# A change to a kernel

A Trainium2 kernel in raw Bass. Each change is traced through the code before it is run; then its result is given, and at the end why.

## The inputs

From the reference program:

~~~python
D_MODEL = 1024
BATCH = 1
SEQ = 512
DEPTH = 1
GRID_W = 64
N_MEM = 256
RMS_EPS = 1e-6
NA_HEADS = 8
NA_HEAD_DIM = 64
NA_WIDTH = NA_HEADS * NA_HEAD_DIM
NA_WIN_R = 8
NA_WIN_C = 16
S5_GROUPS = 16
S5_GROUP_CH = 16
S5_WIDTH = S5_GROUPS * S5_GROUP_CH
S5_STATE = 64
S5_DT_MIN = 1e-3
S5_DT_MAX = 1e-1
XA_HEADS = 4
XA_HEAD_DIM = 64
XA_WIDTH = XA_HEADS * XA_HEAD_DIM
N_BRANCHES = 3
IN_COLS = 3 * NA_WIDTH + S5_WIDTH + XA_WIDTH + N_BRANCHES * D_MODEL
IN_SPLITS = (NA_WIDTH, 2 * NA_WIDTH, 3 * NA_WIDTH, 3 * NA_WIDTH + S5_WIDTH,
             3 * NA_WIDTH + S5_WIDTH + XA_WIDTH)
MOE_GROUPS = 4
MOE_EXPERTS_PER_GROUP = 4
MOE_EXPERTS = MOE_GROUPS * MOE_EXPERTS_PER_GROUP
MOE_TOP_K = 2
MOE_FF = 256
kernel_name = "hybrid_na_s5_memxattn_hmoe_encoder"
~~~

The reference program's inputs, by name, type and shape:

~~~text
x: float32 [1, 512, 1024]
mem: float32 [1, 256, 1024]
norm_mix: float32 [1, 1024]
norm_ffn: float32 [1, 1024]
norm_mem: float32 [1, 1024]
w_in: float32 [1, 1024, 5120]
b_gate: float32 [1, 3072]
na_rpb: float32 [1, 8, 15, 31]
s5_lam_re: float32 [1, 2, 16, 64]
s5_lam_im: float32 [1, 2, 16, 64]
s5_log_dt: float32 [1, 2, 16]
s5_b_re: float32 [1, 2, 16, 64, 16]
s5_b_im: float32 [1, 2, 16, 64, 16]
s5_c_re: float32 [1, 2, 16, 16, 64]
s5_c_im: float32 [1, 2, 16, 16, 64]
s5_d: float32 [1, 256]
s5_w_glu: float32 [1, 256, 512]
w_mem_kv: float32 [1, 1024, 512]
w_br_na: float32 [1, 512, 1024]
w_br_s5: float32 [1, 256, 1024]
w_br_xa: float32 [1, 256, 1024]
w_out: float32 [1, 1024, 1024]
moe_w_coarse: float32 [1, 1024, 4]
moe_b_coarse: float32 [1, 4]
moe_w_fine: float32 [1, 1024, 16]
moe_b_fine: float32 [1, 16]
moe_w_gate: float32 [1, 16, 1024, 256]
moe_w_up: float32 [1, 16, 1024, 256]
moe_w_down: float32 [1, 16, 256, 1024]
final_norm: float32 [1024]
~~~

## The kernel

This version passes the check below. Parts that the changes do not touch are left out, as marked.

~~~python
import math
from contextlib import ExitStack
import concourse.bass as bass
from concourse import mybir
F32, F32R, BF16, I32, U32 = (mybir.dt.float32, mybir.dt.float32r, mybir.dt.bfloat16, mybir.dt.int32,
                             mybir.dt.uint32)
ALU, ACT, AX = mybir.AluOpType, mybir.ActivationFunctionType, mybir.AxisListType
ADD, SUB, MUL = ALU.add, ALU.subtract, ALU.mult
P = 128
D = 1024
KD = D // P
SEQ, GW = 512, 64
ROWS = SEQ // GW
NT = SEQ // P
MEM = 256
NAH, XAH, HD = 8, 4, 64
NAW, S5W, XAW = NAH * HD, 256, XAH * HD
G5, CH5, ST5 = 16, 16, 64
T5 = 8
K5 = SEQ // T5
DP = 2 * G5 // 2
NE, NG4, FF = 16, 4, 256
CAP = P
EPS = 1e-6
RPB_R, RPB_C = 15, 31
WIN = 16
C_U, C_MEMK, C_MEMV, C_QX, C_Q, C_K, C_V, C_GLU = 0, 2, 4, 6, 8, 12, 16, 20
C_S5G, C_S5P, C_XAG, C_XAP, C_NAG, C_NAP, C_OUT = 21, 29, 31, 39, 41, 49, 53
NCH = 61
RAW, HL = 6, 2
UNITS = XAH * NT + NAH * NT
GATE_CHUNKS = [*range(C_S5G, C_S5P), *range(C_XAG, C_XAP), *range(C_NAG, C_NAP)]
# ... lines 33 to 57 left out
TILES = [t for c in range(NCH) for t in tiles_of(c)]
BY_DVE = ("gv", "s5p", "xap", "nap", "xat", "nat")
def taken(g):
    dve = TILES[g][0] in BY_DVE
    return dve, sum((t[0] in BY_DVE) == dve for t in TILES[:g + 1])
def unit(u):
    if u < XAH * NT:
        return False, u % XAH, u // XAH
    u -= XAH * NT
    return True, u % NAH, u // NAH
def window(i):
    lo, hi = max(0, P * i - 64), min(SEQ, P * i + 192)
    return lo, hi - lo, lo - (P * i - 64)
def key_chunks(i):
    lo, n, _ = window(i)
    out = []
    for w in (i, i + 1):
        a, b = max(0, P * w - 64), min(SEQ, P * w + 64)
        out.append((w, b - a, a - lo))
    return out
def build(nc, a, out):
    ctx = ExitStack()
    base = (nc.sbuf_base + 63) // 64 * 64
    def at(name, kb, cols, dt=F32):
        return nc.alloc_sbuf_tensor_at(name, [P, cols], dt, offset=base + int(kb * 1024))
    def v(t, off, *dims, p0=0, pn=P):
        first = t[p0:p0 + pn, 0:1]
        return bass.AP(tensor=first.tensor, offset=first.offset + off, ap=[first.ap[0]] + [list(d) for d in dims])
    sems = {}
    def sem(name):
        if name not in sems:
            sems[name] = ctx.enter_context(nc.semaphore(name))
        return sems[name]
    off = [0.0]
    def small(name, cols, dt=F32):
        t = at(name, off[0], cols, dt)
        off[0] += math.ceil(cols * (2 if dt == BF16 else 4) / 64) * 64 / 1024
        assert off[0] <= 10.5, (name, off[0])
        return t
# ... lines 97 to 103 left out
    bgh = small("bgh", 24)
    stat = small("stat", 64)
    s5s = small("s5s", 16 * 24)
    pw = small("pw", 2 * 9 * DP)
# ... lines 108 to 110 left out
    LR, LI, LDT, GMIX, GFFN, GMEM, BG, DS = 0, 16, 32, 48, 56, 64, 72, 96
    h_hi, h_lo = at("h_hi", 10.5, KD * SEQ, F32R), at("h_lo", 26.5, KD * SEQ, F32R)
    m_hi, m_lo = at("m_hi", 10.5, KD * SEQ, F32R), at("m_lo", 26.5, KD * SEQ, F32R)
    x_sb = at("x_sb", 42.5, NT * D)
    bat = at("bat", 42.5, 2 * DP * P)
    ca = at("ca", 42.5, 2 * DP * P)
# ... lines 117 to 163 left out
    HLK = [10.5, 26.5, 58.5]
# ... lines 165 to 189 left out
    bank = [ctx.enter_context(nc.psum_tensor(f"bank{i}", [P, 512], F32)) for i in range(8)]
    u_dram = nc.dram_tensor("u_scratch", (S5W, SEQ), F32, kind="Internal").ap()
    y_dram = nc.dram_tensor("y_scratch", (P, G5 * K5), F32, kind="Internal").ap()
    h2_dram = nc.dram_tensor("h2_scratch", (SEQ, D), F32, kind="Internal").ap()
    ye_dram = nc.dram_tensor("ye_scratch", (CAP * NE, D), F32, kind="Internal").ap()
    ya_dram = nc.dram_tensor("ya_scratch", (SEQ * NE, D), F32, kind="Internal").ap()
    tok_dram = nc.dram_tensor("tok_scratch", (SEQ * NE, 1), I32, kind="Internal").ap()
    w_in = a["w_in"][0]
    x_nat = a["x"][0].rearrange("(n p) d -> p n d", p=P)
    out_nat = out[0].rearrange("(n p) d -> p n d", p=P)
    def chunk_src(c):
        def cols(w, c0, n=P):
            return w[:, c0:c0 + n].rearrange("(k p) n -> p k n", p=P)
        if c < C_MEMK:
            return cols(w_in, 3 * NAW + P * c)
        if c < C_QX:
            return cols(a["w_mem_kv"][0], P * (c - C_MEMK))
        if c < C_Q:
            return cols(w_in, 3 * NAW + S5W + P * (c - C_QX))
        if c < C_GLU:
            return cols(w_in, P * (c - C_Q))
        if c == C_GLU:
            return cols(a["s5_w_glu"][0], 0, 512)
        g0 = 3 * NAW + S5W + XAW
        for first, branch in ((C_S5G, 1), (C_XAG, 2), (C_NAG, 0)):
            if first <= c < first + 8:
                return cols(w_in, g0 + D * branch + P * (c - first))
        if C_S5P <= c < C_XAG:
            return cols(a["w_br_s5"][0], 512 * (c - C_S5P), 512)
        if C_XAP <= c < C_NAG:
            return cols(a["w_br_xa"][0], 512 * (c - C_XAP), 512)
        if C_NAP <= c < C_OUT:
            return cols(a["w_br_na"][0], 256 * (c - C_NAP), 256)
        half, kp = divmod(c - C_OUT, 4)
        return a["w_out"][0][256 * kp:256 * kp + 256, 512 * half:512 * half + 512].rearrange(
            "(k p) n -> p k n", p=P)
    def unit_src(kind, e):
        one = slice(e, e + 1) if isinstance(e, int) else bass.ds(e, 1)
        if kind == 2:
            w = a["moe_w_down"][0][one].rearrange("o (k p) n -> p (o k) n", p=P)
            return [w[:, k:k + 1, :] for k in range(2)]
        return [a[w][0][one].rearrange("o (k p) n -> p (o k) n", p=P)[:, 4 * kind:4 * kind + 4, :]
                for w in ("moe_w_gate", "moe_w_up")]
    def unit_dst(kind, slot):
        if kind == 2:
            return [v(eraw, 2048 * slot + D * k, [D, 1], [1, D]) for k in range(2)]
        return [v(eraw, 2048 * slot + FF * j, [2 * FF, 4], [1, FF]) for j in range(2)]
    def counted(ins, name, n=1):
        return ins.then_inc(sem(name), n)
    def s5(i):
        return v(s5s, DP * i, [1, DP])
    def pcol(c, n=1):
        return v(prt, c, [1, n])
    def pv(b, off, *dims, p0=0, pn=P):
        return v(bank[b], off, *dims, p0=p0, pn=pn)
    def raw32(x):
        return x.bitcast(F32)
    def needed(eng):
        eng.wait_ge(sem("flag"), 1)
        return eng.value_load(flag[0:1, 0:1], min_val=0, max_val=1) > 0
    def newton(x, y, t, link):
        for _ in range(2):
            link(nc.vector.tensor_tensor(t, y, y, MUL))
            link(nc.vector.tensor_tensor(t, t, x, MUL))
            link(nc.vector.tensor_scalar(t, t, -0.5, 1.5, MUL, ADD))
            link(nc.vector.tensor_tensor(y, y, t, MUL))
    def wait_taken(eng, g):
        dve, n = taken(g)
        eng.wait_ge(sem("dve_took" if dve else "act_took"), n)
    def chunk_used(eng, c):
        if c < C_OUT:
            eng.wait_ge(sem("tile"), sum(len(tiles_of(i)) for i in range(c + 1)))
        else:
            eng.wait_ge(sem("out_k"), c - C_OUT + 1)
    def store_y(pool, e):
        pool.wait_ge(sem("y_a"), e + 1)
        pool.wait_ge(sem("y_d"), e + 1)
        pool.dma_start(ye_dram.rearrange("(s e) d -> s e d", e=NE)[0:P, e, :],
                       v(ysb, D * (e % 2), [1, D])).then_inc(sem(f"y_st{e % 2}"), 16)
    OUT_BANK = ((2, 3, 4, 5), (6, 7, 0, 1))
    g_of = {t: g for g, t in enumerate(TILES)}
    turned = [("mv", 0), ("mv", 1), ("v", 0), ("v", 1), ("v", 2), ("v", 3)]
    block = ctx.enter_context(nc.Block())
    @block.sync
    def _(sp):
        for n in range(NT):
            sp.dma_start(v(x_sb, D * n, [1, D]), x_nat[:, n, :]).then_inc(sem("x_in"), 16)
        def load(c):
            if c >= RAW:
                sp.wait_ge(sem("w_lo_done"), c - RAW + 1)
            src = chunk_src(c)
            k, n = src.shape[1], src.shape[2]
            sp.dma_start(v(raw, 1024 * (c % RAW), [n, k], [1, n]), src).then_inc(sem(f"w_in{c % RAW}"), 16)
        load(0)
        sp.dma_start(v(mem_sb, 0, [D, 2], [1, D]), a["mem"][0].rearrange("(n p) d -> p n d", p=P)).then_inc(
            sem("mem_in"), 16)
        for c in range(1, C_NAG):
            load(c)
        sp.wait_ge(sem("s5_y"), 2)
        sp.dma_start(v(x_sb, 0, [D, NT], [1, D]), x_nat).then_inc(sem("x_again"), 16)
        for c in range(C_NAG, NCH):
            load(c)
        def load_unit(kind, e, slot):
            for dst, src in zip(unit_dst(kind, slot), unit_src(kind, e)):
                sp.dma_start(dst, src).then_inc(sem(f"e_in{slot}"), 16)
        sp.wait_ge(sem("prod"), 24)
        load_unit(0, 0, 0)
        load_unit(1, 0, 1)
        def loads(e, slots, freed):
            for kind, ee, slot, f in ((0, e, slots[0], freed), (1, e, slots[1], freed + 1),
                                      (2, e - 1, slots[2], freed + 2)):
                sp.wait_ge(sem("e_lo_done"), f)
                load_unit(kind, ee, slot)
        load_unit(0, 1, 2)
        load_unit(1, 1, 3)
        load_unit(2, 0, 4)
        load_unit(0, 2, 5)
        sp.wait_ge(sem("e_lo_done"), 1)
        load_unit(1, 2, 0)
        sp.wait_ge(sem("e_lo_done"), 2)
        load_unit(2, 1, 1)
        with sp.Fori(0, 6) as i:
            loads(2 * i + 3, (2, 3, 4), 6 * i + 3)
            loads(2 * i + 4, (5, 0, 1), 6 * i + 6)
        loads(15, (2, 3, 4), 39)
        sp.wait_ge(sem("e_lo_done"), 42)
        load_unit(2, 15, 5)
        with sp.If(needed(sp)):
            with sp.Fori(0, 3) as j:
                with sp.Fori(0, NE) as e:
                    sp.wait_ge(sem("ov_idx"), 16 * (NE * j + e) + 16)
                    for kind in range(3):
                        for dst, src in zip(unit_dst(kind, kind), unit_src(kind, e)):
                            sp.dma_start(dst, src).then_inc(sem("ov_in"), 16)
        for n in range(NT):
            sp.wait_ge(sem("out_ready"), n + 1)
            sp.dma_start(out_nat[:, n, :], v(x_sb, D * n, [1, D])).then_inc(sem("out_done"), 16)
        sp.wait_ge(sem("out_done"), 16 * NT)
    @block.scalar
    def _(act):
        def rows(w, r, n):
            act.dma_start(v(prm, 0, [1, P], p0=r, pn=n), w).then_inc(sem("prm_in"), 16)
        rows(a["s5_lam_re"][0].rearrange("d (p g) n -> (d p) (g n)", g=2), LR, DP)
        rows(a["s5_lam_im"][0].rearrange("d (p g) n -> (d p) (g n)", g=2), LI, DP)
        rows(a["norm_mix"][0].rearrange("(k p) -> k p", p=P), GMIX, KD)
        rows(a["norm_ffn"][0].rearrange("(k p) -> k p", p=P), GFFN, KD)
        rows(a["norm_mem"][0].rearrange("(k p) -> k p", p=P), GMEM, KD)
        rows(a["b_gate"][0].rearrange("(k p) -> k p", p=P), BG, 3 * KD)
        rows(a["s5_d"][0].rearrange("(k p) -> k p", p=P), DS, 2)
        act.dma_start(v(stat, 60, [1, 2], p0=LDT, pn=DP),
                      a["s5_log_dt"][0].rearrange("d (p g) -> (d p) g", g=2)).then_inc(sem("prm_in"), 16)
        for ri, w in enumerate(("s5_c_re", "s5_c_im")):
            src = a[w][0].rearrange("d (h g) c n -> (g c) (d h) n", g=8)
            for twice in range(2):
                act.dma_start(v(cn, 512 * ri + 64 * twice, [P, 4], [1, 64]), src).then_inc(sem("c_in"), 16)
        for ri, w in enumerate(("s5_b_re", "s5_b_im")):
            act.dma_start(v(bb, 256 * ri, [CH5, DP], [1, CH5]),
                          a[w][0].rearrange("d (p g) n c -> (g n) (d p) c", g=2)).then_inc(sem("b_in"), 16)
        act.dma_start(v(lbias, 0, [1, 4]), a["moe_b_coarse"].partition_broadcast(P)).then_inc(sem("lb_in"), 16)
        act.dma_start(v(lbias, 4, [1, 16]), a["moe_b_fine"].partition_broadcast(P)).then_inc(sem("lb_in"), 16)
        def hi(c):
            act.wait_ge(sem(f"w_in{c % RAW}"), 16 * (c // RAW + 1))
            if c >= HL:
                chunk_used(act, c - HL)
            act.copy(v(w_hi, 1024 * (c % HL), [1, 1024]), v(raw, 1024 * (c % RAW), [1, 1024])).then_inc(
                sem("w_hi_done"), 1)
        act.wait_ge(sem("x_in"), 16 * NT)
        for n in range(NT):
            act.activation(v(squares, D * n, [1, D]), v(x_sb, D * n, [1, D]), ACT.Square, accum_out=v(stat, n, [1, 1]))
        act.wait_ge(sem("mem_in"), 16)
        for n in range(2):
            ins = act.activation(v(squares, D * (NT + n), [1, D]), v(mem_sb, D * n, [1, D]), ACT.Square,
                                 accum_out=v(stat, NT + n, [1, 1]))
        ins.then_inc(sem("squares"), 1)
        act.wait_ge(sem("means"), 1)
        act.activation(v(stat, 16, [1, 6]), v(stat, 8, [1, 6]), ACT.Sqrt).then_inc(sem("roots"), 1)
        hi(0)
        hi(1)
        act.wait_ge(sem("prt_ready"), 1)
        act.activation(s5(2), pcol(LDT, DP), ACT.Exp).then_inc(sem("s5_exp"), 1)
        act.wait_ge(sem("s5_arg"), 1)
        act.activation(s5(4), s5(3), ACT.Exp).then_inc(sem("s5_exp"), 1)
        act.activation(s5(5), s5(3), ACT.Exp, scale=float(T5)).then_inc(sem("s5_exp"), 1)
        act.wait_ge(sem("c_turned"), 2)
        for ri in range(2):
            for g2 in range(2):
                for h in range(4):
                    src = pv(2 + ri, P * h + 16 * g2, [32, 4], [1, 16], p0=64 * g2, pn=64)
                    for part, scale in ([(0, 1.0)] if ri == 0 else [(1, 1.0), (2, -1.0)]):
                        ins = act.mul(v(ct, 256 * part + 64 * h, [16, 4], [1, 16], p0=64 * g2, pn=64), src, scale)
            ins.then_inc(sem("ct_ready"), 1)
        act.wait_ge(sem("s5_arg"), 2)
        act.activation(v(s5s, 16 * 6, [1, 32]), v(s5s, 16 * 8, [1, 32]), ACT.Sin).then_inc(sem("s5_sin"), 1)
        def turn_hi(b):
            act.wait_ge(sem("turned"), b + 1)
            if b < KD:
                act.activation(v(h_hi, SEQ * b, [1, ROWS], [ROWS, GW]), pv(4 + b % 4, 0, [GW, ROWS], [1, GW]),
                               ACT.Identity, scale=pcol(GMIX + b)).then_inc(sem("turn_hi"), 1)
            else:
                act.activation(v(mm_hi, MEM * (b - KD), [1, MEM]), pv(4 + b % 4, 0, [1, MEM]),
                               ACT.Identity, scale=pcol(GMEM + b - KD)).then_inc(sem("turn_hi"), 1)
        for b in range(KD):
            turn_hi(b)
        def take(g):
            kind, m = TILES[g]
            if kind in ("xat", "nat"):
                act.wait_ge(sem("tile"), g + 1)
                dst = xa_hi if kind == "xat" else na_hi
                act.copy(v(dst, SEQ * m, [1, SEQ]), pv(g % 2, 0, [1, SEQ])).then_inc(sem("o_hi"), 1)
            if kind in BY_DVE:
                return
            act.wait_ge(sem("tile"), g + 1)
            if kind == "u":
                ins = act.copy(v(uT, SEQ * m, [64, 8], [8, 8], [1, 8]), pv(g % 2, 0, [8, 8], [1, 8], [64, 8]))
            elif kind == "mk":
                ins = act.copy(v(kmT, MEM * m, [1, MEM]), pv(g % 2, 0, [1, MEM]))
            elif kind in ("mv", "v"):
                j = turned.index((kind, m))
                if j >= 2:
                    act.wait_ge(sem("v_turned"), j - 1)
                else:
                    act.wait_ge(sem("tok_zero"), 16)
                n = MEM if kind == "mv" else SEQ
                ins = act.copy(v(vt, SEQ * (j % 2), [1, n]), pv(g % 2, 0, [1, n]))
            elif kind == "qx":
                ins = act.mul(v(qxT, SEQ * m, [1, SEQ]), pv(g % 2, 0, [1, SEQ]), HD ** -0.5)
            elif kind == "q":
                if m == 0:
# ... lines 418 to 433 left out
        def exp(u):
            na, h, i = unit(u)
            act.wait_ge(sem("smax"), u + 1)
            if u >= 3:
                act.wait_ge(sem("p_turned"), u - 2)
            n = window(i)[1] if na else MEM
            src = v(ssb, 256 * (u % 3), [1, n]) if na else pv(2 + u % 2, 0, [1, n])
            act.activation(v(pr, 256 * (u % 3), [1, n]), src, ACT.Exp, bias=v(soft, 8 * (u % 8) + 1, [1, 1]),
                           accum_out=v(soft, 8 * (u % 8) + 2, [1, 1])).then_inc(sem("exp"), 1)
# ... lines 443 to 454 left out
        def slot(s):
            if s < UNITS:
                exp(s)
            if 0 <= s - 2 < UNITS:
                take_p(s - 2)
# ... lines 460 to 476 left out
        def take_y():
            act.wait_ge(sem("s5_y"), 2)
            for g2 in range(2):
                ins = act.copy(v(ypk, 64 * g2, [P, 8], [1, 64]), pv(2 + g2, 0, [64, 8], [1, 64]))
            ins.then_inc(sem("y_took"), 1)
            act.wait_ge(sem("y_took"), 1)
            act.dma_start(y_dram, v(ypk, 0, [1, G5 * K5])).then_inc(sem("y_out"), 16)
        def load_y():
            act.wait_ge(sem("y_out"), 16)
            for g in range(G5):
                act.dma_start(v(yT, SEQ * (g // 8), [K5, T5], [1, K5], p0=16 * (g % 8), pn=16),
                              y_dram.rearrange("(t c) (g k) -> c t g k", c=16, k=K5)[:, :, g, :]).then_inc(
                                  sem("y_in"), 16)
        g = 0
        s = 0
        for c in range(C_OUT):
            if c in GATE_CHUNKS:
                for _ in range(2):
                    slot(s)
                    s += 1
            if c == C_NAP:
                for _ in range(4):
                    slot(s)
                    s += 1
            for _ in tiles_of(c):
                take(g)
                g += 1
            hi(c + 2) if c + 2 < NCH else None
            if c == 1:
                act.wait_ge(sem("act_took"), 2)
                act.dma_start(u_dram.rearrange("(m p) n -> p m n", p=P),
                              v(uT, 0, [SEQ, 2], [1, SEQ])).then_inc(sem("u_out"), 16)
                for b in range(KD, 2 * KD):
                    turn_hi(b)
            if c == 3:
                for q in range(4):
                    act.wait_ge(sem("flipped"), q + 1)
                    for h in range(2):
                        ins = act.copy(v(ez, 512 * q + 256 * h, [8, 32], [1, 8]),
                                       pv(4 + q % 2, 256 * h, [1, 32], [RPB_C, 8]))
                    ins.then_inc(sem("bias_ready"), 1)
            if c == 7:
                take_s5_matrices()
            if c == 15:
                take_y()
            if c == 16:
                load_y()
            if c == 18:
                act.wait_ge(sem("gelu_in"), 1)
                act.activation(v(glut, 0, [1, 2 * SEQ]), v(yT, 0, [1, 2 * SEQ]), ACT.Tanh,
                               scale=math.sqrt(2 / math.pi)).then_inc(sem("gelu_t"), 1)
        for k in range(KD):
            act.wait_ge(sem("prod"), 2 * KD + k + 1)
            act.mul(v(m_hi, SEQ * k, [1, GW], [GW, ROWS]), v(merged, SEQ * k, [ROWS, GW], [1, ROWS]), 0.5).then_inc(
                sem("m_hi"), 1)
        for c in range(C_OUT + 2, NCH):
            hi(c)
        act.wait_ge(sem("prod"), 3 * KD)
        act.dma_start(v(gffb, 0, [1, D]), a["norm_ffn"].partition_broadcast(P)).then_inc(sem("gf_in"), 16)
        act.wait_ge(sem("out_k"), 8)
        act.dma_start(v(wcf, 0, [20, KD], [1, 4]),
                      a["moe_w_coarse"][0].rearrange("(k p) n -> p k n", p=P)).then_inc(sem("wcf_in"), 16)
        act.dma_start(v(wcf, 4, [20, KD], [1, 16]),
                      a["moe_w_fine"][0].rearrange("(k p) n -> p k n", p=P)).then_inc(sem("wcf_in"), 16)
        act.dma_start(v(gfin, 0, [1, D]), a["final_norm"].partition_broadcast(P)).then_inc(sem("gfin_in"), 16)
        def sums(done, spare):
            for n in range(NT):
                act.wait_ge(sem("x2"), done + n + 1)
                ins = act.activation(v(spare, D * n, [1, D]), v(x_sb, D * n, [1, D]), ACT.Square,
                                     accum_out=v(stat, n, [1, 1]))
            ins.then_inc(sem("squares"), 1)
            act.wait_ge(sem("means"), 2 + done // NT)
            act.activation(v(stat, 16, [1, NT]), v(stat, 8, [1, NT]), ACT.Sqrt).then_inc(sem("roots"), 1)
        sums(0, h2T)
        for b in range(KD):
            act.wait_ge(sem("h2_turned"), b + 1)
            act.copy(v(h2T, SEQ * b, [1, SEQ]), pv(b % 4, 0, [1, SEQ])).then_inc(sem("h2_took"), 1)
        act.wait_ge(sem("route_arg"), 1)
        act.activation(v(rt, 960, [1, 20]), v(rt, 960, [1, 20]), ACT.Exp).then_inc(sem("route_exp"), 1)
        def unit_hi(n, j, load, dst):
            act.wait_ge(sem(f"e_in{j}"), 32 * load)
            if not (isinstance(n, int) and n < 3):
                act.wait_ge(sem("e_used"), n - 2)
            act.copy(v(e_hi[dst], 0, [1, 2048]), v(eraw, 2048 * j, [1, 2048])).then_inc(sem("e_hi_done"), 1)
        def xt_take(e):
            for j in range(2):
                act.wait_ge(sem("xt"), 2 * e + j + 1)
                act.copy(v(xt_hi, 512 * j, [1, 512]), pv(4 + j, 0, [1, 512])).then_inc(sem("xt_hi"), 1)
        def step(e, odd, loads, stored):
            peeled = isinstance(e, int)
            if not peeled or e >= 1:
                act.wait_ge(sem("at"), e)
                act.copy(v(at_hi, 0, [1, 256]), pv(6, 0, [1, 256])).then_inc(sem("at_hi"), 1)
            if not peeled or e < 15:
                unit_hi(3 * e + 2, 5 if odd else 2, loads[0], 2)
            if not peeled or e < 16:
                act.wait_ge(sem("e_used"), 2 if peeled and e == 0 else 3 * e + 1)
                if not peeled or e >= 1:
                    act.wait_ge(sem("act_a"), e)
                act.activation(v(act_t, 0, [1, FF]), pv(1 if odd else 0, 0, [1, FF]), ACT.Tanh,
                               scale=0.5).then_inc(sem("tanh"), 1)
            if not peeled or e < 15:
                unit_hi(3 * e + 3, 0 if odd else 3, loads[1], 0)
                xt_take(e + 1)
                unit_hi(3 * e + 4, 1 if odd else 4, loads[2], 1)
            elif e == 15:
                unit_hi(47, 5, 8, 2)
            if not peeled or e >= 1:
                act.wait_ge(sem("e_used"), 48 if peeled and e == 16 else 3 * e + 2)
                if stored is not None:
                    act.wait_ge(sem(f"y_st{0 if odd else 1}"), stored)
                act.copy(v(ysb, 0 if odd else D, [1, 512]), pv(2, 0, [1, 512])).then_inc(sem("y_a"), 1)
        unit_hi(0, 0, 1, 0)
        unit_hi(1, 1, 1, 1)
        xt_take(0)
        for e in range(3):
            step(e, e % 2 == 1, [(3 * e + j) // 6 + 1 for j in (2, 3, 4)], None)
        with act.Fori(0, 6) as i:
            step(2 * i + 3, True, (i + 2, i + 3, i + 3), 16 * i + 16)
            step(2 * i + 4, False, (i + 3, i + 3, i + 3), 16 * i + 16)
        step(15, True, None, 16 * 7)
        step(16, False, None, 16 * 7)
        with act.If(needed(act)):
            with act.Fori(0, 3) as j:
                with act.Fori(0, NE) as e:
                    it = NE * j + e + 1
                    act.wait_ge(sem("ov_xt"), it)
                    for b in range(2):
                        ins = act.copy(v(xtf, 512 * b, [1, 512]), pv(4 + b, 0, [1, 512]))
                    ins.then_inc(sem("ov_x"), 1)
                    act.wait_ge(sem("ov_gu"), it)
                    act.activation(v(act_t, 0, [1, FF]), pv(0, 0, [1, FF]), ACT.Tanh, scale=0.5).then_inc(
                        sem("ov_tanh"), 1)
                    act.wait_ge(sem("ov_at"), it)
                    act.copy(v(atf, 0, [1, 256]), pv(6, 0, [1, 256])).then_inc(sem("ov_ac"), 1)
                    act.wait_ge(sem("ov_down"), it)
                    for b in range(2):
                        ins = act.copy(v(ysb, 512 * b, [1, 512]), pv(2 + b, 0, [1, 512]))
                    ins.then_inc(sem("ov_y"), 1)
        sums(NT, eraw)
    @block.vector
    def _(dve):
        count = {}
        def done(ins, name):
            ins.then_inc(sem(name), 1)
            count[name] = count.get(name, 0) + 1
            dve.wait_ge(sem(name), count[name])
        def link(ins):
            done(ins, "dve_chain")
        def mean(n, name):
            link(dve.tensor_scalar(v(stat, 8, [1, n]), v(stat, 0, [1, n]), 1.0 / D, EPS, MUL, ADD))
            done(dve.tensor_scalar(v(stat, 8, [1, n]), v(stat, 8, [1, n]), 1.0, None, MUL), name)
        def root(n, k):
            dve.wait_ge(sem("roots"), k)
            link(dve.reciprocal(v(stat, 24, [1, n]), v(stat, 16, [1, n])))
            newton(v(stat, 8, [1, n]), v(stat, 24, [1, n]), v(stat, 32, [1, n]), link)
        def cmul(o, x, y, t):
            dve.tensor_tensor(o[0], x[0], y[0], MUL)
            dve.tensor_tensor(t[0], x[1], y[1], MUL)
            dve.tensor_tensor(o[1], x[0], y[1], MUL)
            link(dve.tensor_tensor(t[1], x[1], y[0], MUL))
            dve.tensor_tensor(o[0], o[0], t[0], SUB)
            link(dve.tensor_tensor(o[1], o[1], t[1], ADD))
        def lo(c):
            dve.wait_ge(sem("w_hi_done"), c + 1)
            s = 1024 * (c % HL)
            dve.tensor_tensor(v(w_lo, s, [1, 1024]), v(raw, 1024 * (c % RAW), [1, 1024]),
                              raw32(v(w_hi, s, [1, 1024])), SUB).then_inc(sem("w_lo_done"), 1)
        dve.wait_ge(sem("prm_in"), 16 * 8)
        done(dve.tensor_copy(v(prm, 0, [64, 2], [1, 64], p0=LDT, pn=DP),
                             v(stat, 60, [1, 2], [0, 64], p0=LDT, pn=DP)), "prm_ready")
        dve.wait_ge(sem("squares"), 1)
        mean(6, "means")
        root(6, 1)
        for n in range(NT):
            dve.tensor_scalar(v(x_sb, D * n, [1, D]), v(x_sb, D * n, [1, D]), v(stat, 24 + n, [1, 1]), None,
                              MUL).then_inc(sem("normed"), 1)
        for n in range(2):
            dve.tensor_scalar(v(mem_sb, D * n, [1, D]), v(mem_sb, D * n, [1, D]),
                              v(stat, 24 + NT + n, [1, 1]), None, MUL).then_inc(sem("normed"), 1)
        dve.wait_ge(sem("prm_turned"), 1)
        done(dve.tensor_copy(v(prt, 0, [1, 98]), pv(0, 0, [1, 98])), "prt_ready")
        dve.tensor_scalar(v(bgh, 0, [1, 24]), pcol(BG, 24), 0.5, None, MUL)
        dve.tensor_scalar(s5(0), pcol(LR, DP), -1e-4, None, ALU.min)
        link(dve.tensor_copy(s5(1), pcol(LI, DP)))
        dve.wait_ge(sem("s5_exp"), 1)
        done(dve.tensor_tensor(s5(3), s5(0), s5(2), MUL), "s5_arg")
        link(dve.tensor_tensor(s5(8), s5(1), s5(2), MUL))
        link(dve.tensor_scalar(s5(9), s5(8), math.pi / 2, None, ADD))
        two = v(s5s, DP * 8, [1, 2 * DP])
        turns, t32 = v(s5s, DP * 10, [1, 2 * DP]), v(s5s, DP * 12, [1, 2 * DP])
        link(dve.tensor_scalar(turns, two, 1 / (2 * math.pi), 12582912.0, MUL, ADD))
        link(dve.tensor_scalar(turns, turns, -12582912.0, None, ADD))
        link(dve.tensor_copy(s5(9), s5(8)))
        c1 = 6.28125
        c2 = float.fromhex("0x1.fb4p-10")
        c3 = 2 * math.pi - c1 - c2
        for c in (c1, c2, c3):
            link(dve.scalar_tensor_tensor(two, turns, -c, two, MUL, ADD))
        link(dve.tensor_scalar(s5(9), s5(9), math.pi / 2, None, ADD))
        link(dve.tensor_scalar(t32, two, 3.1415925, -3.1415925, ALU.min, ALU.max))
        done(dve.tensor_copy(two, t32), "s5_arg")
        def turn_lo(b):
            dve.wait_ge(sem("turn_hi"), b + 1)
            if b < KD:
                o = [[1, ROWS], [ROWS, GW]]
                dve.scalar_tensor_tensor(v(h_lo, SEQ * b, *o), pv(4 + b % 4, 0, [GW, ROWS], [1, GW]),
                                         pcol(GMIX + b), raw32(v(h_hi, SEQ * b, *o)), MUL, SUB).then_inc(
                                             sem("turn_lo"), 1)
            else:
                k = b - KD
                dve.scalar_tensor_tensor(v(mm_lo, MEM * k, [1, MEM]), pv(4 + b % 4, 0, [1, MEM]),
                                         pcol(GMEM + k), raw32(v(mm_hi, MEM * k, [1, MEM])), MUL,
                                         SUB).then_inc(sem("turn_lo"), 1)
        for b in range(KD):
            turn_lo(b)
        lo(0)
        lo(1)
        PW = 9 * DP
        def power(l, n=1):
            return [v(pw, PW * ri + DP * l, [DP, n], [1, DP]) for ri in range(2)]
        def disc():
            dve.wait_ge(sem("s5_sin"), 1)
            dve.wait_ge(sem("s5_exp"), 3)
            dve.memset(v(pw, 0, [1, DP]), 1.0)
            dve.memset(v(pw, PW, [1, DP]), 0.0)
            dve.tensor_tensor(v(pw, DP, [1, DP]), s5(4), s5(7), MUL)
            link(dve.tensor_tensor(v(pw, PW + DP, [1, DP]), s5(4), s5(6), MUL))
# ... lines 705 to 727 left out
        def square():
            cmul([s5(20), s5(21)], [s5(18), s5(19)], [s5(18), s5(19)], [s5(22), s5(23)])
            dve.tensor_copy(s5(18), s5(20))
            link(dve.tensor_copy(s5(19), s5(21)))
        def bbar():
            dve.wait_ge(sem("b_in"), 32)
            b = [v(bb, 256 * r, [16, DP], [1, 16]) for r in range(2)]
            f = [v(s5s, DP * (10 + r), [1, DP], [0, 16]) for r in range(2)]
            cmul([v(bb, 512 + 256 * r, [16, DP], [1, 16]) for r in range(2)], b, f,
                 [v(junk, 256 * r, [16, DP], [1, 16]) for r in range(2)])
        def ba_piece(d, last):
            for h in range(2):
                o = [v(ba, 2048 * r + 1024 * d + 512 * h, [P, 4], [16, 8], [1, 16]) for r in range(2)]
                x = [v(pw, PW * r + (7 * DP if d == 0 else 0) + 8 * d + 4 * h, [1, 4],
                       [-DP if d == 0 else DP, 8], [0, 16]) for r in range(2)]
                y = [v(bb, 512 + 256 * r + 128 * d + 64 * h, [16, 4], [0, 8], [1, 16]) for r in range(2)]
                cmul(o, x, y, [v(phase, 512 * r, [P, 4], [16, 8], [1, 16]) for r in range(2)])
            if last:
                done(dve.tensor_copy(s5(22), s5(0)), "ba_ready")
        def phases():
            ph = 2 * DP * K5 // 2
# ... lines 749 to 760 left out
        def decays():
            dve.tensor_copy(v(decay, 0, [K5, DP], [1, K5]), v(s5s, DP * 5, [1, DP], [0, K5]))
            link(dve.memset(v(st, 0, [1, 4 * 8 * (K5 + 1)]), 0.0))
            dve.memset(v(decay, 0, [K5, 8]), 0.0)
            link(dve.memset(v(decay, 8 * K5 + K5 - 1, [K5, 8]), 0.0))
        HALF = DP * K5
        DW = 8 * K5
        def ph_of(d, r):
            return v(phase, HALF * r + DW * d + (K5 - 1 if d else 0), [K5, 8], [-1 if d else 1, K5])
        def rotate_in():
            for d in range(2):
                dve.wait_ge(sem("w5"), 2 * d + 2)
                w = [pv(4 + 2 * d + r, 0, [K5, 8], [1, K5]) for r in range(2)]
                z = [v(wz, HALF * r + DW * d, [K5, 8], [1, K5]) for r in range(2)]
                t = [v(tmp, HALF * r + DW * d, [K5, 8], [1, K5]) for r in range(2)]
                dve.tensor_tensor(z[0], w[0], ph_of(d, 0), MUL)
                dve.tensor_tensor(t[0], w[1], ph_of(d, 1), MUL)
                dve.tensor_tensor(z[1], w[1], ph_of(d, 0), MUL)
                done(dve.tensor_tensor(t[1], w[0], ph_of(d, 1), MUL), "w5_took")
                dve.tensor_tensor(z[0], z[0], t[0], ADD)
                link(dve.tensor_tensor(z[1], z[1], t[1], SUB))
        def scans():
            for d in range(2):
                for r in range(2):
                    o = HALF * r + DW * d + (DW - 1 if d else 0)
                    step = -1 if d else 1
                    ins = dve.tensor_tensor_scan(v(tmp, o, [step, DW]),
                                                 v(decay, DW * d + (DW - 1 if d else 0), [step, DW]),
                                                 v(wz, o, [step, DW]), 0.0, MUL, ADD)
            link(ins)
        def rotate_out():
            for d in range(2):
                z = [v(tmp, HALF * r + DW * d, [K5, 8], [1, K5]) for r in range(2)]
                t = [v(wz, HALF * r + DW * d, [K5, 8], [1, K5]) for r in range(2)]
                o = [v(st, (2 * r + d) * 8 * (K5 + 1) + (1 - d), [K5 + 1, 8], [1, K5]) for r in range(2)]
                dve.tensor_tensor(o[0], z[0], ph_of(d, 0), MUL)
                dve.tensor_tensor(t[0], z[1], ph_of(d, 1), MUL)
                dve.tensor_tensor(o[1], z[1], ph_of(d, 0), MUL)
                link(dve.tensor_tensor(t[1], z[0], ph_of(d, 1), MUL))
                dve.tensor_tensor(o[0], o[0], t[0], SUB)
                done(dve.tensor_tensor(o[1], o[1], t[1], ADD), "states")
        def gelu_arg():
            dve.wait_ge(sem("y_in"), 16 * G5)
            for m in range(2):
                ins = dve.scalar_tensor_tensor(v(yg, SEQ * m, [1, SEQ]), v(uT, SEQ * m, [1, SEQ]),
                                               pcol(DS + m), v(yT, SEQ * m, [1, SEQ]), MUL, ADD)
            link(ins)
            y, t = v(yg, 0, [1, 2 * SEQ]), v(yT, 0, [1, 2 * SEQ])
            link(dve.tensor_tensor(t, y, y, MUL))
            link(dve.tensor_scalar(t, t, 0.044715, 1.0, MUL, ADD))
            done(dve.tensor_tensor(t, t, y, MUL), "gelu_in")
        def gelu():
            dve.wait_ge(sem("gelu_t"), 1)
            y = v(yg, 0, [1, 2 * SEQ])
            link(dve.scalar_tensor_tensor(y, v(glut, 0, [1, 2 * SEQ]), 1.0, y, ADD, MUL))
            h = v(y_hi, 0, [1, 2 * SEQ])
            link(dve.tensor_scalar(h, y, 0.5, None, MUL))
            done(dve.scalar_tensor_tensor(v(y_lo, 0, [1, 2 * SEQ]), y, 0.5, raw32(h), MUL, SUB), "y_split")
        def take(g):
            kind, m = TILES[g]
# ... lines 821 to 852 left out
        def v_take(j):
            kind, m = turned[j]
            dve.wait_ge(sem("v_turned"), j + 1)
            if kind == "mv":
                ins = dve.tensor_copy(v(vm, P * m, [XAW, 2], [1, P]), pv(6, 0, [P, 2], [1, P]))
            else:
                dve.tensor_copy(v(vw, NAW + P * m, [NAW, 3], [1, P]), pv(6, P, [P, 3], [1, P]))
                dve.tensor_copy(v(vw, P * m, [1, P], pn=64), pv(6, 0, [1, P], pn=64))
                ins = dve.tensor_copy(v(vw, 4 * NAW + P * m, [1, P], pn=64), pv(7, 0, [1, P], pn=64))
            ins.then_inc(sem("v_took"), 1)
# ... lines 863 to 876 left out
        def take_o(u):
            na, h, i = unit(u)
            dve.wait_ge(sem("pv"), u + 1)
            link(dve.reciprocal(v(soft, 8 * (u % 8) + 3, [1, 1]), v(soft, 8 * (u % 8) + 2, [1, 1])))
            dst = v(onat, 512 * i + HD * h, [1, HD]) if na else v(onx, 256 * i + HD * h, [1, HD])
            dve.tensor_scalar(dst, pv(6 + u % 2, 0, [1, HD]), v(soft, 8 * (u % 8) + 3, [1, 1]), None,
                              MUL).then_inc(sem("o_took"), 1)
        def slot(s):
            if s < UNITS:
                smax(s)
            if 0 <= s - 4 < UNITS:
                take_o(s - 4)
# ... lines 889 to 940 left out
        for half in range(2):
            dve.wait_ge(sem("out_k"), 4 * half + 4)
            for n in range(NT):
                xs = v(x_sb, D * n + 512 * half, [1, 512])
                ins = dve.tensor_tensor(xs, pv(OUT_BANK[half][n], 0, [1, 512]), xs, ADD)
                if half:
# ... lines 947 to 951 left out
        for n in range(NT):
            dve.scalar_tensor_tensor(v(h2, D * n, [1, D]), v(x_sb, D * n, [1, D]), v(stat, 24 + n, [1, 1]),
                                     v(gffb, 0, [1, D]), MUL, MUL).then_inc(sem("h2"), 1)
        lg = v(rt, 0, [20, NT], [1, 20])
# ... lines 956 to 969 left out
        link(ins)
        m = [v(rt, 640 + 64 * j, [1, 64]) for j in range(2)]
        for j in range(2):
            ins = dve.tensor_tensor(v(rt, 640 + 64 * j, [16, NT], [4, 4], [1, 4]),
                                    v(rt, 480 + 80 * j + 4, [20, NT], [4, 4], [1, 4]),
                                    v(rt, 480, [20, NT], [1, 4], [0, 4]), MUL)
        link(ins)
        done(dve.tensor_tensor(v(selb, 0, [1, 64]), m[0], m[1], ADD), "chosen")
        for j in range(2):
            ins = dve.tensor_tensor(v(rt, 768 + 64 * j, [16, NT], [1, 16]), v(rt, 640 + 64 * j, [16, NT], [1, 16]),
                                    v(rt, 4, [20, NT], [1, 16]), MUL)
        ins2 = dve.tensor_reduce(v(rt, 908, [1, NT]), v(rt, 0, [20, NT], [1, 4]), AX.X, ALU.max)
        link(ins2)
        link(dve.tensor_reduce(v(rt, 896, [1, 8]), v(rt, 768, [16, 8], [1, 16]), AX.X, ADD))
        dve.tensor_tensor(v(rt, 960, [4, NT], [1, 4]), v(rt, 0, [20, NT], [1, 4]), v(rt, 908, [1, NT], [0, 4]), SUB)
        done(dve.tensor_tensor(v(rt, 976, [1, NT]), v(rt, 900, [1, NT]), v(rt, 896, [1, NT]), SUB), "route_arg")
        dve.wait_ge(sem("places"), 1)
        dve.wait_ge(sem("iotas"), 1)
        link(dve.scalar_tensor_tensor(v(rt, 768, [16, NT], [1, 16]), pv(6, 0, [16, NT], [1, 16]), float(NE),
                                      v(rt, 1040, [0, NT], [1, 16]), MUL, ADD))
        for j in range(2):
            ins = dve.tensor_tensor(v(rt, 480 + 64 * j, [1, 64]), m[j], v(rt, 768, [1, 64]), MUL)
        link(ins)
        link(dve.tensor_reduce(v(rt, 1000, [1, 8]), v(rt, 480, [16, 8], [1, 16]), AX.X, ADD))
        done(dve.tensor_copy(v(rowi, 0, [1, 8]), v(rt, 1000, [1, 8])), "rows")
        link(dve.tensor_reduce(v(rt, 1010, [1, 1]), pv(6, 64, [1, 16]), AX.X, ALU.max))
        done(dve.tensor_scalar(v(flag, 0, [1, 1]), v(rt, 1010, [1, 1]), float(CAP), None, ALU.is_gt), "flag")
        dve.wait_ge(sem("route_exp"), 1)
        dve.tensor_reduce(v(rt, 1012, [1, NT]), v(rt, 960, [4, NT], [1, 4]), AX.X, ADD)
        link(dve.tensor_scalar(v(rt, 1016, [1, NT]), v(rt, 976, [1, NT]), 1.0, None, ADD))
        link(dve.tensor_tensor(v(rt, 1012, [1, NT]), v(rt, 1012, [1, NT]), v(rt, 1016, [1, NT]), MUL))
        link(dve.reciprocal(v(wts, 0, [1, NT]), v(rt, 1012, [1, NT])))
        link(dve.tensor_tensor(v(wts, 4, [1, NT]), v(wts, 0, [1, NT]), v(rt, 976, [1, NT]), MUL))
        def unit_lo(n, j, dst):
            dve.wait_ge(sem("e_hi_done"), n + 1)
            dve.tensor_tensor(v(e_lo[dst], 0, [1, 2048]), v(eraw, 2048 * j, [1, 2048]),
                              raw32(v(e_hi[dst], 0, [1, 2048])), SUB).then_inc(sem("e_lo_done"), 1)
        def xt_rest(e):
            for j in range(2):
                dve.wait_ge(sem("xt_hi"), 2 * e + j + 1)
                dve.tensor_tensor(v(xt_lo, 512 * j, [1, 512]), pv(4 + j, 0, [1, 512]),
                                  raw32(v(xt_hi, 512 * j, [1, 512])), SUB).then_inc(sem("xt_lo"), 1)
        def step(e, odd, stored):
            peeled = isinstance(e, int)
            if not peeled or e >= 1:
                dve.wait_ge(sem("at_hi"), e)
                dve.tensor_tensor(v(at_lo, 0, [1, 256]), pv(6, 0, [1, 256]), raw32(v(at_hi, 0, [1, 256])),
                                  SUB).then_inc(sem("at_lo"), 1)
            if not peeled or e < 15:
                unit_lo(3 * e + 2, 5 if odd else 2, 2)
            if not peeled or e < 16:
                b = 1 if odd else 0
                dve.wait_ge(sem("tanh"), e + 1)
                dve.scalar_tensor_tensor(v(act_s, 0, [1, FF]), v(act_t, 0, [1, FF]), 1.0, pv(b, 0, [1, FF]),
                                         ADD, MUL).then_inc(sem("act_s"), 1)
                dve.wait_ge(sem("act_s"), e + 1)
                dve.scalar_tensor_tensor(v(act_a, 0, [1, FF]), v(act_s, 0, [1, FF]), 0.5, pv(b, FF, [1, FF]),
                                         MUL, MUL).then_inc(sem("act_a"), 1)
            if not peeled or e < 15:
                unit_lo(3 * e + 3, 0 if odd else 3, 0)
                xt_rest(e + 1)
                unit_lo(3 * e + 4, 1 if odd else 4, 1)
            elif e == 15:
                unit_lo(47, 5, 2)
            if not peeled or e >= 1:
                dve.wait_ge(sem("e_used"), 48 if peeled and e == 16 else 3 * e + 2)
                if stored is not None:
                    dve.wait_ge(sem(f"y_st{0 if odd else 1}"), stored)
                dve.tensor_copy(v(ysb, 512 + (0 if odd else D), [1, 512]), pv(3, 0, [1, 512])).then_inc(
                    sem("y_d"), 1)
        unit_lo(0, 0, 0)
        unit_lo(1, 1, 1)
        xt_rest(0)
        for e in range(3):
            step(e, e % 2 == 1, None)
        with dve.Fori(0, 6) as i:
            step(2 * i + 3, True, 16 * i + 16)
            step(2 * i + 4, False, 16 * i + 16)
        step(15, True, 16 * 7)
        step(16, False, 16 * 7)
        with dve.If(needed(dve)):
            with dve.Fori(0, 3) as j:
                with dve.Fori(0, NE) as e:
                    it = NE * j + e + 1
                    dve.wait_ge(sem("ov_tanh"), it)
                    dve.scalar_tensor_tensor(v(act_s, 0, [1, FF]), v(act_t, 0, [1, FF]), 1.0, pv(0, 0, [1, FF]),
                                             ADD, MUL).then_inc(sem("ov_s"), 1)
                    dve.wait_ge(sem("ov_s"), it)
                    dve.scalar_tensor_tensor(v(act_a, 0, [1, FF]), v(act_s, 0, [1, FF]), 0.5,
                                             pv(0, FF, [1, FF]), MUL, MUL).then_inc(sem("ov_a"), 1)
        for n in range(NT):
            xs = v(x_sb, D * n, [1, D])
            dve.wait_ge(sem(f"yg{n}"), 32)
            link(dve.scalar_tensor_tensor(xs, v(y0, D * n, [1, D]), v(wts, n, [1, 1]), xs, MUL, ADD))
            dve.scalar_tensor_tensor(xs, v(y1, D * n, [1, D]), v(wts, 4 + n, [1, 1]), xs, MUL, ADD).then_inc(
                sem("x2"), 1)
        dve.wait_ge(sem("squares"), 3)
        mean(NT, "means")
        root(NT, 3)
        dve.wait_ge(sem("gfin_in"), 16)
        for n in range(NT):
            xs = v(x_sb, D * n, [1, D])
            dve.scalar_tensor_tensor(xs, xs, v(stat, 24 + n, [1, 1]), v(gfin, 0, [1, D]), MUL, MUL).then_inc(
                sem("out_ready"), 1)
    @block.tensor
    def _(pe):
        def split(dst, w, x, first, last):
            pe.matmul(dst, w[0], x[0], start=first, stop=False)
            pe.matmul(dst, w[0], x[1], start=False, stop=False)
            return pe.matmul(dst, w[1], x[0], start=False, stop=last)
        pe.wait_ge(sem("consts"), 1)
        pe.wait_ge(sem("prm_ready"), 1)
        pe.transpose(pv(0, 0, [1, 98]), v(prm, 0, [1, P], pn=98), v(ident, 0, [1, 98], pn=98)).then_inc(
            sem("prm_turned"), 1)
        pe.wait_ge(sem("c_in"), 64)
        for ri in range(2):
            for h in range(4):
                ins = pe.transpose(pv(2 + ri, P * h, [1, P]), v(cn, 512 * ri + P * h, [1, P]), v(ident, 0, [1, P]))
            ins.then_inc(sem("c_turned"), 1)
        def turn(b):
            pe.wait_ge(sem("normed"), NT if b < KD else NT + 2)
            if b >= 4:
                pe.wait_ge(sem("turn_lo"), b - 3)
            for n in range(NT if b < KD else 2):
                src = v(x_sb, D * n + P * b, [1, P]) if b < KD else v(mem_sb, D * n + P * (b - KD), [1, P])
                ins = pe.transpose(pv(4 + b % 4, P * n, [1, P]), src, v(ident, 0, [1, P]))
            ins.then_inc(sem("turned"), 1)
# ... lines 1097 to 1158 left out
        def s5_inputs():
            pe.wait_ge(sem("mg_took"), 4)
            pe.wait_ge(sem("u_in"), 16 * T5)
            for d in range(2):
                for ri in range(2):
                    for p in range(8):
                        for g2 in range(2):
                            ins = pe.matmul(pv(4 + 2 * d + ri, K5 * p, [1, K5], p0=64 * g2, pn=64),
                                            v(bat, 2048 * ri + P * (8 * d + p) + 64 * g2, [1, 64]),
                                            v(upk, K5 * (2 * p + g2), [1, K5]), start=True, stop=True)
                    ins.then_inc(sem("w5"), 1)
# ... lines 1170 to 1217 left out
        def chunks_of(u):
            na, h, i = unit(u)
            return key_chunks(i) if na else [(0, P, 0), (1, P, P)]
        def turn_p(u):
            pe.wait_ge(sem("exp"), u + 1)
            if u >= 2:
                pe.wait_ge(sem("p_taken"), u - 1)
            for k, (_, n, a0) in enumerate(chunks_of(u)):
                ins = pe.transpose(pv(4 + u % 2, P * k, [1, P], pn=n), v(pr, 256 * (u % 3) + a0, [1, n]),
                                   v(ident, 0, [1, P]))
            ins.then_inc(sem("p_turned"), 1)
        def weighted(u):
            na, h, i = unit(u)
            pe.wait_ge(sem("p_taken"), u + 1)
            if u >= 2:
                pe.wait_ge(sem("o_took"), u - 1)
            for k, (w, n, _) in enumerate(chunks_of(u)):
                vals = v(vw, NAW * w + HD * h, [1, HD], pn=n) if na else v(vm, XAW * w + HD * h, [1, HD])
                ins = pe.matmul(pv(6 + u % 2, 0, [1, HD]), v(pts, 256 * (u % 2) + P * k, [1, P], pn=n), vals,
                                start=k == 0, stop=k == 1)
            ins.then_inc(sem("pv"), 1)
        def slot(s):
            if s < UNITS:
                scores(s)
            if 0 <= s - 2 < UNITS:
                turn_p(s - 2)
            if 0 <= s - 4 < UNITS:
                weighted(s - 4)
# ... lines 1246 to 1330 left out
        def tokens(e, odd, gathered):
            pe.wait_ge(sem(f"xg{1 if odd else 0}"), gathered)
            if not (isinstance(e, int) and e == 0):
                pe.wait_ge(sem("xt_lo"), 2 * e)
            for j in range(2):
                for k in range(4):
                    ins = pe.transpose(pv(4 + j, P * k, [1, P]), v(xg, (D if odd else 0) + 512 * j + P * k, [1, P]),
                                       v(ident, 0, [1, P]))
                ins.then_inc(sem("xt"), 1)
        def gate_up(e, n, half, s3, odd):
            pe.wait_ge(sem("e_lo_done"), n + 1)
            for k in range(4):
                kk = 4 * half + k
                ins = split(pv(1 if odd else 0, 0, [1, 512]), [v(x, P * kk, [1, P]) for x in (xt_hi, xt_lo)],
                            [v(w[s3], 512 * k, [1, 512]) for w in (e_hi, e_lo)], kk == 0, kk == KD - 1)
            ins.then_inc(sem("e_used"), 1)
# ... lines 1347 to 1418 left out
    def _(pool):
        count = [0]
        def link(ins):
            ins.then_inc(sem("pool_chain"), 1)
            count[0] += 1
            pool.wait_ge(sem("pool_chain"), count[0])
        def one_where(t, cols, base_):
            return pool.affine_select(out=v(t, 0, [1, cols]), in_=v(t, 0, [1, cols]), compare_op=ALU.not_equal,
                                      fill=1.0, base=base_, pattern=[[-1, cols]], channel_multiplier=1)
# ... lines 1428 to 1449 left out
        link(pool.affine_select(out=v(upper, 0, [1, P]), in_=v(upper, 0, [1, P]), compare_op=ALU.is_gt, fill=0.0,
                                base=0, pattern=[[1, P]], channel_multiplier=-1))
        def mask(kind, p0, pn, step, cm, base_):
            t = v(maskb, 256 * kind, [8, 32], [1, 8], p0=p0, pn=pn)
            link(pool.affine_select(out=t, in_=t, compare_op=ALU.is_ge, fill=-1e30, base=base_ + cm * p0,
                                    pattern=[[step, 32], [0, 8]], channel_multiplier=cm))
# ... lines 1456 to 1463 left out
        PW = 9 * DP
# ... lines 1465 to 1482 left out
        link(pool.iota(v(idx, 0, [1, NE]), pattern=[[1, NE]], base=0, channel_multiplier=0))
# ... lines 1484 to 1500 left out
        def gather(e):
            pool.indirect_dma_start(out=v(xg, D * (e % 2), [1, D]), out_offset=None, in_=h2_dram,
                                    in_offset=bass.IndirectOffsetOnAxis(ap=v(idx, e, [1, 1]), axis=0)).then_inc(
                                        sem(f"xg{e % 2}"), 16)
# ... lines 1505 to 1515 left out
        def last_gathers(src):
            for n in range(NT):
                for j, dst in enumerate((y0, y1)):
                    pool.indirect_dma_start(out=v(dst, D * n, [1, D]), out_offset=None, in_=src,
                                            in_offset=bass.IndirectOffsetOnAxis(ap=v(rowi, 4 * j + n, [1, 1]),
                                                                                axis=0)).then_inc(sem(f"yg{n}"), 16)
# ... lines 1522 to 1545 left out
_INS = ["x", "mem", "norm_mix", "norm_ffn", "norm_mem", "w_in", "b_gate", "na_rpb", "s5_lam_re", "s5_lam_im",
# ... lines 1547 to 1549 left out
def kernel(**inputs):
# ... lines 1551 to 1555 left out
    for name in _INS:
        w = np.ascontiguousarray(inputs[name])
        arrays[f"in_{name}"] = w
        args[name] = nc.dram_tensor(f"in_{name}", w.shape, mybir.dt.from_np(w.dtype), kind="ExternalInput").ap()
    out = nc.dram_tensor("out_0", (1, SEQ, D), F32, kind="ExternalOutput").ap()
# ... lines 1561 to 1563 left out
~~~

## The check

Each version is built for the chip and then run in the instruction-level simulator with its race detector on. The run must end, and the outputs must be finite and agree with the reference within bounds. A version can fail by a data race, a semaphore race, a deadlock, NaN or inf, wrong values, a read of memory that it has not written, or a refusal by the build. The simulator fills memory that was never written with NaN and refuses most reads of bytes that still belong to an earlier tile. The race detector takes semaphore waits and drains, with what follows from them, as order. Queue order serves between TensorE's matmuls and transposes, except in the row-tile case below; on another engine it does not order a compute instruction's write after an earlier compute instruction's read, whatever the distance. It also counts as data races, when nothing orders them, two engines on one PSUM bank and 32-partition quadrant, reads included; two matmuls from different row tiles of one tiling mode into one bank and quadrant; and two Pool instructions in which different Q7 cores both read or both write the same 16 partitions, the cores being counted from each operand's start partition. A wait on an engine's compute instruction covers its earlier compute instructions. Most reads of SBUF or PSUM bytes last written under another tensor's name are refused, padding included.

## Change 1, to the kernel above

~~~diff
--- before.py
+++ after.py
@@ -250,9 +250,8 @@
     def newton(x, y, t, link):
         for _ in range(2):
             link(nc.vector.tensor_tensor(t, y, y, MUL))
-            link(nc.vector.tensor_tensor(t, t, x, MUL))
-            link(nc.vector.tensor_scalar(t, t, -0.5, 1.5, MUL, ADD))
-            link(nc.vector.tensor_tensor(y, y, t, MUL))
+            link(nc.vector.scalar_tensor_tensor(t, t, -0.5, x, MUL, MUL))
+            link(nc.vector.scalar_tensor_tensor(y, t, 1.5, y, ADD, MUL))
     def wait_taken(eng, g):
         dve, n = taken(g)
         eng.wait_ge(sem("dve_took" if dve else "act_took"), n)
@@ -273,7 +272,7 @@
     @block.sync
     def _(sp):
         for n in range(NT):
-            sp.dma_start(v(x_sb, D * n, [1, D]), x_nat[:, n, :]).then_inc(sem("x_in"), 16)
+            sp.dma_start(v(x_sb, D * n, [1, D]), x_nat[:, n, :]).then_inc(sem(f"x_in{n}"), 16)
         def load(c):
             if c >= RAW:
                 sp.wait_ge(sem("w_lo_done"), c - RAW + 1)
@@ -353,8 +352,10 @@
                 chunk_used(act, c - HL)
             act.copy(v(w_hi, 1024 * (c % HL), [1, 1024]), v(raw, 1024 * (c % RAW), [1, 1024])).then_inc(
                 sem("w_hi_done"), 1)
-        act.wait_ge(sem("x_in"), 16 * NT)
+        act.wait_ge(sem("stat_set"), 1)
+        act.activation(v(stat, 40, [1, 1]), v(stat, 48, [1, 1]), ACT.Sqrt)
         for n in range(NT):
+            act.wait_ge(sem(f"x_in{n}"), 16)
             act.activation(v(squares, D * n, [1, D]), v(x_sb, D * n, [1, D]), ACT.Square, accum_out=v(stat, n, [1, 1]))
         act.wait_ge(sem("mem_in"), 16)
         for n in range(2):
@@ -540,6 +541,7 @@
                       a["moe_w_fine"][0].rearrange("(k p) n -> p k n", p=P)).then_inc(sem("wcf_in"), 16)
         act.dma_start(v(gfin, 0, [1, D]), a["final_norm"].partition_broadcast(P)).then_inc(sem("gfin_in"), 16)
         def sums(done, spare):
+            act.activation(v(stat, 41 + done // NT, [1, 1]), v(stat, 48, [1, 1]), ACT.Sqrt)
             for n in range(NT):
                 act.wait_ge(sem("x2"), done + n + 1)
                 ins = act.activation(v(spare, D * n, [1, D]), v(x_sb, D * n, [1, D]), ACT.Square,
@@ -576,8 +578,8 @@
                 act.activation(v(act_t, 0, [1, FF]), pv(1 if odd else 0, 0, [1, FF]), ACT.Tanh,
                                scale=0.5).then_inc(sem("tanh"), 1)
             if not peeled or e < 15:
+                xt_take(e + 1)
                 unit_hi(3 * e + 3, 0 if odd else 3, loads[1], 0)
-                xt_take(e + 1)
                 unit_hi(3 * e + 4, 1 if odd else 4, loads[2], 1)
             elif e == 15:
                 unit_hi(47, 5, 8, 2)
@@ -642,6 +644,7 @@
             s = 1024 * (c % HL)
             dve.tensor_tensor(v(w_lo, s, [1, 1024]), v(raw, 1024 * (c % RAW), [1, 1024]),
                               raw32(v(w_hi, s, [1, 1024])), SUB).then_inc(sem("w_lo_done"), 1)
+        dve.memset(v(stat, 48, [1, 1]), 1.0).then_inc(sem("stat_set"), 1)
         dve.wait_ge(sem("prm_in"), 16 * 8)
         done(dve.tensor_copy(v(prm, 0, [64, 2], [1, 64], p0=LDT, pn=DP),
                              v(stat, 60, [1, 2], [0, 64], p0=LDT, pn=DP)), "prm_ready")
@@ -1026,8 +1029,8 @@
                 dve.scalar_tensor_tensor(v(act_a, 0, [1, FF]), v(act_s, 0, [1, FF]), 0.5, pv(b, FF, [1, FF]),
                                          MUL, MUL).then_inc(sem("act_a"), 1)
             if not peeled or e < 15:
+                xt_rest(e + 1)
                 unit_lo(3 * e + 3, 0 if odd else 3, 0)
-                xt_rest(e + 1)
                 unit_lo(3 * e + 4, 1 if odd else 4, 1)
             elif e == 15:
                 unit_lo(47, 5, 2)
~~~

### Trace

1. The diff, hunk by hunk.
- `newton`: four linked DVE ops per pass become three; touches `stat` through `root`.
- SP x loads: semaphore `x_in` becomes `x_in0` to `x_in3`.
- ACT start: waits `stat_set`, runs a Sqrt from `stat` column 48 to column 40, then waits `x_in{n}` per n.
- `sums`: a Sqrt from column 48 to column 41 or 42.
- ACT `step`: `xt_take(e + 1)` moves ahead of `unit_hi(3 * e + 3, ...)`.
- DVE start: memset of `stat` column 48, increment of `stat_set`.
- DVE `step`: `xt_rest(e + 1)` moves ahead of `unit_lo(3 * e + 3, ...)`.

2. `newton` arithmetic. The op order is fixed by `scalar_tensor_tensor(two, turns, -c, two, MUL, ADD)`: (in0 op0 scalar) op1 in1. Pass: t = y·y; t = (t·-0.5)·x; y = (t+1.5)·y. The old pass gave y·(1.5 - 0.5·x·y²), the same value up to rounding. All operands are fp32 columns in SBUF starting at partition 0, so no quadrants differ.

3. Is each read after write ordered on DVE? The Trainium skill's VectorE page warns that the pipeline drain does not make a same-engine read after a write safe. `link` is `done(ins, "dve_chain")`, which increments and then waits the running count. Every new op is wrapped in `link`, and `count` is kept at build time, so fewer ops simply give smaller counts. The closing line is `dve.wait_ge(sem(name), count[name])`.

4. `x_in{n}`. SP issues four DMAs, n = 0..3, each adding 16 to its own semaphore. ACT at n waits `x_in{n}` >= 16 and squares `x_sb` columns 1024n to 1024n+1023, exactly the bytes of that DMA. Only one DMA feeds each semaphore, so 16 is the full count. The Trainium skill's DMA page says only the full 16 means that all data landed.

5. Did another reader depend on the old total? DVE normalises `x_sb` after `squares` >= 1; that increment is on the last mem Square, behind ACT's four waits. So all four x loads are still covered. No printed line waits on the old `x_in`. The later reload uses `x_again` and is behind `s5_y`.

6. `stat` columns. The buffer has 64. In use: 0..5 sums, 8..13 means, 16..21 roots, 24..29 and 32..37 for `root(6, ...)`, 60..61 for the parameter DMA on partitions 32..47. New columns 40, 41, 42 and 48 lie outside these in every printed line. `sums(0, ...)` writes 41; `sums(NT, ...)` has done//NT = 1 and writes 42. Nothing reads 40 to 42.

7. Who writes column 48 before it is read? `dve.memset(v(stat, 48, [1, 1]), 1.0)` covers all 128 partitions under the name `stat`, and ACT waits `stat_set` >= 1 before the first Sqrt. The later reads in `sums` follow that wait on the same queue, and no printed line rewrites the column. `small` gives `stat` bytes below 10.5 KB, apart from `h_hi`, which starts at 10.5. The input is 1.0, so Sqrt gives no NaN.

8. Could the new start wait hang? The memset is the first DVE instruction in the printed body, ahead of `prm_in`. ACT has by then issued all parameter DMAs, which DVE needs next. No cycle arises. Four net new semaphore names are added; the printed names amount to roughly 130, under the 256 on the core in the Trainium skill's overview, of which some are reserved.

9. Unit numbering for the moved MoE lines. SP's loads run (0,0),(1,0),(0,1),(1,1),(2,0),(0,2),(1,2),(2,1). So units 0 and 1 are expert 0's gate/up halves; unit 3e+2 is half 0 of expert e+1, 3e+3 is half 1 of e+1, 3e+4 is down of e. The PE `step` is partly left out.

10. Does the earlier `xt_take(e + 1)` overwrite `xt_hi` while `gate_up(e)` reads it? The last reader for e is unit 3e (unit 1 for e = 0). ACT waited `e_used` >= 3e+1, or 2 when e = 0, before `tanh`, which stands ahead of the moved call. For e = 0: 2 covers units 0 and 1. For e = 7: 22 covers units 0..21, and unit 21 is half 1 of expert 7. For e = 14: 43 covers unit 42. The removed precedence of `unit_hi(3e+3)` waited `e_used` >= 3e+1, no more than this. Closed by the tanh wait.

11. `xt_lo`: DVE waits `xt_hi` >= 2(e+1)+j+1, whose increments come from ACT copies behind that same `e_used` wait, so PE's reads of the old `xt_lo` are covered transitively. Banks 4 and 5: ACT reads bank 4+j after `xt`, DVE reads it only after `xt_hi`, and the next `tokens` waits `xt_lo` >= 2e of its own e. No two engines meet on one bank here.

12. Deadlock question: ACT now needs `xt` 2e+3 and 2e+4 before supplying unit 3e+3. If PE issued `tokens(e+1)` after consuming unit 3e+3, that would hang. But `gate_up` of expert e+1, half 0 (unit 3e+2), itself reads `xt_hi` and `xt_lo` of e+1, so `tokens(e+1)` must precede it, and the counted `e_used` order puts unit 3e+3 after 3e+2. Unit 3e+2 is converted earlier in the same ACT and DVE steps. The `tokens` wait on `xg` is fed by pool gathers, whose driving lines are left out; `xt_take(e+1)` was already before `unit_hi(3e+4)` and `y_a`, and those relations are unchanged.

13. Weight buffers. `unit_hi(3e+3)` still waits `e_used` >= 3e+1 before refilling `e_hi[0]`, last used by unit 3e. `unit_lo` waits `e_hi_done` >= n+1, and the unit order 3e+2, 3e+3, 3e+4 is kept on both engines, so `e_lo_done` values keep their meaning for SP and PE. ACT and DVE both place the xt work before 3e+3, so their mutual order agrees: `xt_hi` is raised before DVE asks for it. A PE wait on `e_lo_done` now covers at least as much xt work as before. In the Fori bodies e is 2i+3 and 2i+4; the same inequalities hold.

14. Weighing. The riskiest new access is ACT's earlier write of `xt_hi` against PE's `gate_up(e)` reads, closed by `act.wait_ge(sem("e_used"), 2 if peeled and e == 0 else 3 * e + 1)`. The remaining doubt is the unseen PE and pool order, which the data need of unit 3e+2 constrains. The forecast is that the version passes.

Verdict before the run: it passes the check (chance of passing: 90 in 100).

### Result

The version passed the check.

## Why change 1 passed

A near version failed with a semaphore race:

~~~text
SemaphoreRace: Activation (I-466) waits for semaphore $100 x_in >= 16, which can be met by SP (I-160) (incremented it to 16) and also by SP (I-163) (incremented it to 64): on hardware the wait may pass after either.
~~~

From that version to this one:

~~~diff
--- before.py
+++ after.py
@@ -273,5 +273,5 @@
     def _(sp):
         for n in range(NT):
-            sp.dma_start(v(x_sb, D * n, [1, D]), x_nat[:, n, :]).then_inc(sem("x_in"), 16)
+            sp.dma_start(v(x_sb, D * n, [1, D]), x_nat[:, n, :]).then_inc(sem(f"x_in{n}"), 16)
         def load(c):
             if c >= RAW:
@@ -356,5 +356,5 @@
         act.activation(v(stat, 40, [1, 1]), v(stat, 48, [1, 1]), ACT.Sqrt)
         for n in range(NT):
-            act.wait_ge(sem("x_in"), 16 * (n + 1))
+            act.wait_ge(sem(f"x_in{n}"), 16)
             act.activation(v(squares, D * n, [1, D]), v(x_sb, D * n, [1, D]), ACT.Square, accum_out=v(stat, n, [1, 1]))
         act.wait_ge(sem("mem_in"), 16)
@@ -542,5 +542,5 @@
         act.dma_start(v(gfin, 0, [1, D]), a["final_norm"].partition_broadcast(P)).then_inc(sem("gfin_in"), 16)
         def sums(done, spare):
-            act.activation(v(stat, 40, [1, 1]), v(stat, 48, [1, 1]), ACT.Sqrt)
+            act.activation(v(stat, 41 + done // NT, [1, 1]), v(stat, 48, [1, 1]), ACT.Sqrt)
             for n in range(NT):
                 act.wait_ge(sem("x2"), done + n + 1)
~~~

The easiest place to break is ACT's new early start on x. The passing kernel waited once, `act.wait_ge(sem("x_in"), 16 * NT)`: 64 is the total of all four loads, so no subset could meet it. Now ACT squares block n as soon as that block is in, and nothing orders the four loads' increments among themselves, so each wait must identify one DMA.

This version does so: SP's load n raises `sem(f"x_in{n}")` by 16, and ACT waits `act.wait_ge(sem(f"x_in{n}"), 16)` before it squares `v(x_sb, D * n, [1, D])`. One DMA feeds each semaphore, so 16 is its full count.

The near version kept one `x_in` and waited `16 * (n + 1)`. Its message says the wait for 16 can be met by SP (I-160), which brought it to 16, and also by SP (I-163), which brought it to 64. The Trainium skill's DMA page gives the rule: engine completions of a later DMA can fill the count before the earlier one has fully landed, so transfers in flight together that are waited for one by one need a semaphore each. On a chip the near version could square stale bytes (not run).

DVE's overwrite of `x_sb` still waits for `squares`, raised behind all four ACT waits.

The trace in hindsight. Step 4 decided it: one DMA per semaphore, with 16 as the full count, which is exactly what the near version lacked. Step 5 then kept the DVE overwrite of `x_sb` behind all four loads. Step 14 ranked a different access as the riskiest, but that does not undo the closing in step 4. Step 12 rested partly on left-out PE and pool lines, and the pass settles its hang doubt for the simulator. Step 8's "roughly 130" semaphore names is an estimate; the build's acceptance settles that the names fit.

To carry over. When one wait for the total of several DMAs is split into a wait per transfer, check that each transfer has its own semaphore, or that each later increment is ordered after the wait or after the increments that the wait counts: otherwise partial totals on a shared one can be met by a later transfer.
